# A change to a kernel

A Trainium2 kernel in Tile for eight cores. Each change is traced through the code before it is run; then its result is given, and at the end why.

## The inputs

From the reference program:

~~~python
D_MODEL = 1024
BATCH = 1
SEQ = 2048
DEPTH = 1
GRID_W = 64
CTX_LEN = 256
D_MIX = D_MODEL
D_CONF = D_MIX // 4
D_SC = D_MIX // 4
GLA_HEADS = 4
GLA_DK = D_MIX // 4 // GLA_HEADS
GLA_DV = D_MIX // 2 // GLA_HEADS
GLA_RANK = 16
GLA_TAU = 16.0
GLA_CHUNK = 32
CONF_K = 31
SC_K = 3
N_EXPERTS = 16
EC_FACTOR = 2
D_EXPERT = D_MODEL
EPS = 1e-6
CONF_IN = 2 * D_CONF
GLA_QK = GLA_HEADS * GLA_DK
GLA_V = GLA_HEADS * GLA_DV
SC_IN = 3 * D_SC
OFF_Q = CONF_IN
OFF_K = OFF_Q + GLA_QK
OFF_V = OFF_K + GLA_QK
OFF_AF = OFF_V + GLA_V
OFF_AB = OFF_AF + GLA_RANK
OFF_R = OFF_AB + GLA_RANK
OFF_SC = OFF_R + GLA_V
D_IN = OFF_SC + SC_IN
SPLITS = [OFF_Q, OFF_K, OFF_V, OFF_AF, OFF_AB, OFF_R, OFF_SC]
kernel_name = 'hybrid_conformer_gla_shortconv_ec_moe_dit'
~~~

The reference program's inputs, by name, type and shape, before any split over the cores:

~~~text
x: bfloat16 [1, 2048, 1024]
c: bfloat16 [1, 1024]
ctx: bfloat16 [1, 256, 1024]
c_ctx: bfloat16 [1024]
ada_w: bfloat16 [1, 1024, 6144]
ada_b: bfloat16 [1, 6144]
norm1_w: bfloat16 [1, 1024]
norm2_w: bfloat16 [1, 1024]
w_in: bfloat16 [1, 1024, 2848]
conf_dw_w: bfloat16 [1, 31, 256]
conf_dw_b: bfloat16 [1, 256]
conf_ln_w: bfloat16 [1, 256]
conf_ln_b: bfloat16 [1, 256]
gla_wa_f: bfloat16 [1, 16, 256]
gla_ba_f: bfloat16 [1, 256]
gla_wa_b: bfloat16 [1, 16, 256]
gla_ba_b: bfloat16 [1, 256]
gla_gn_w: bfloat16 [1, 512]
sc_w: bfloat16 [1, 3, 256]
sc_b: bfloat16 [1, 256]
w_out: bfloat16 [1, 1024, 1024]
router_w: bfloat16 [1, 1024, 16]
exp_w1: bfloat16 [1, 16, 1024, 1024]
exp_w3: bfloat16 [1, 16, 1024, 1024]
exp_w2: bfloat16 [1, 16, 1024, 1024]
final_norm_w: bfloat16 [1024]
~~~

## The kernel

This version passes the check below. Parts that the changes do not touch are left out, as marked.

~~~python
import numpy as np
import ml_dtypes
import concourse.bass as bass
from concourse import mybir
from concourse.libnrt import PhysicalAddress, get_dma_mask_from_physical, logical_to_physical_core_id
BF = mybir.dt.bfloat16
F16 = mybir.dt.float16
F32 = mybir.dt.float32
I32 = mybir.dt.int32
U32 = mybir.dt.uint32
A = mybir.AluOpType
AF = mybir.ActivationFunctionType
AX = mybir.AxisListType
P = 128
D = 1024
KT = 8
SEQ = 2048
TOK = 256
CAP = 256
WIN = 64
EPS = 1e-6
GROUPS = [list(range(8))]
O_Q, O_K, O_V, O_AF, O_R, O_SC, D_IN = 512, 768, 1024, 1536, 1568, 2080, 2848
def input_shard_spec():
    ax = ("core_a", "core_b", "hbm")
    return {
        "ada_w": (None, None, ax),
        "exp_w1": (None, ax, None, None),
        "exp_w3": (None, ax, None, None),
        "exp_w2": (None, ax, None, None),
    }
def _pid_table():
    rows = np.zeros((8, 170), np.float32)
    for r in range(8):
# ... lines 35 to 55 left out
    return rows
def _mask34():
    m = np.zeros((8, 96), np.float32)
    for r in range(8):
        f, b = float(r < 4), float(r >= 4)
        m[r, 0:16] = f
        m[r, 16:32] = b
        m[r, 32] = f
        m[r, 33] = b
        m[r, 64:96] = m[r, 0:32]
    return m
def kernel(tc, ins, outs):
    nc = tc.nc
    V, S, G, T, SY = nc.vector, nc.scalar, nc.gpsimd, nc.tensor, nc.sync
# ... lines 70 to 72 left out
    eye = np.eye(P, dtype=np.float32)
# ... lines 74 to 77 left out
    cb = np.concatenate([eye, wd, trl, blk, np.tile(np.arange(256)[None, :], (P, 1))], 1).astype(bf)
# ... lines 79 to 103 left out
    modr = nc.dram_tensor("modr", [8, P], F32)
    h2_all = nc.dram_tensor("h2_all", [SEQ, D], F16)
    ysend = [nc.dram_tensor("ysend%d" % e, [8 * WIN, D if e == 0 else D // 2], BF) for e in range(3)]
    def allgather(dst, src, pattern, local=False):
        with tc.collective(replica_groups=GROUPS, shared_outs=[dst], sems=1) as cc:
            (rv,) = cc.sems
            inc = cc.remote_dma_broadcast_einops(dst, src, remote_sem=rv, repeat=pattern)
            cc.wait_inc(rv, inc, acquire=[dst])
    def alltoall(dst, src, pattern):
        with tc.collective(replica_groups=GROUPS, shared_outs=[dst], sems=1) as cc:
            (rv,) = cc.sems
            inc = cc.remote_dma_broadcast_einops(dst, src, remote_sem=rv, rearrange=pattern)
            cc.wait_inc(rv, inc, acquire=[dst])
    with tc.sbuf_pool(name="const", bufs=1) as cp, tc.sbuf_pool(name="big", bufs=1) as wp, \
            tc.sbuf_pool(name="keep", bufs=1) as kp:
        cbt = cp.tile([P, 4 * P + 256], BF, name="cbt")
        ident = cbt[:, 0:P]
# ... lines 121 to 123 left out
        iota = cbt[:, 4 * P:4 * P + 256]
        par = cp.tile([P, P], BF, name="par")
        par2 = cp.tile([P, P], BF, name="par2")
        pidt = cp.tile([P, 170], F32, name="pidt")
        ltm = cp.tile([P, 2 * P], I32, name="ltm")
        cft = cp.tile([P, 8], F32, name="cft")
        selt = cp.tile([6, P + 2], BF, name="selt")
        tvt = cp.tile([P, 16, 3], BF, name="tvt")
        d0t = cp.tile([P, 64], F32, name="d0t")
        ones2 = cp.tile([P, 256], BF, name="ones2")
        ones = ones2[:, 0:P]
        onef = cp.tile([P, P], F32, name="onef")
        eps = cp.tile([P, 1], F32, name="eps")
        one1 = cp.tile([P, 1], F32, name="one1")
        epso = cp.tile([P, 1], F32, name="epso")
        zrow = cp.tile([P, D], BF, name="zrow")
        dum = cp.tile([P, 1], F32, name="dum")
        M5b = kp.tile([P, D], F32, name="M5b")
        FNb = kp.tile([P, D], BF, name="FNb")
        rw = kp.tile([P, KT, 16], BF, name="rw")
        with tc.sbuf_pool(name="mix", bufs=1) as mp, tc.psum_pool(name="ps1", bufs=1) as pp:
            def ps():
                return pp.tile([P, 512], F32, name="mm", tag="mm", bufs=4)
            def pstr(dt=F16):
                return pp.tile([P, 1024], dt, name="tr", tag="tr", bufs=2)
            tc_ms = tc.manual_schedule(engines={mybir.EngineType.PE, mybir.EngineType.Activation, mybir.EngineType.DVE, mybir.EngineType.SP, mybir.EngineType.Pool})
            tc_ms.__enter__()
            adat = wp.tile([P, KT, 768], BF, name="adat", offset=49152)
            xt = mp.tile([P, 2, D], BF, name="xt", tag="t_sc")
            xh = mp.tile([2, D], BF, name="xh", tag="t_xh")
            cx = mp.tile([P, 2, D], BF, name="cx", tag="t_cx")
            xsrc = ins["x"][0]
            winA = wp.tile([P, KT, 1056], BF, name="winA", offset=0)
# ... lines 157 to 178 left out
            wap = mp.tile([96, 4, P], BF, name="wap")
            wac = mp.tile([96, 64], BF, name="wac")
            wac2 = mp.tile([96, 2, 64], BF, name="wac2")
            m34 = mp.tile([96, 1], F32, name="m34")
            aT = mp.tile([96, 512], F16, name="aT")
            Pp = mp.tile([P, 5, 257], F32, name="Pp")
# ... lines 185 to 199 left out
            parT = cp.tile([P, P], F32, name="parT")
            idf16 = cp.tile([P, P], F16, name="idf16")
            idf32 = cp.tile([P, P], F32, name="idf32")
            ss = mp.tile([P, 5], F32, name="ss")
# ... lines 204 to 207 left out
            sT = mp.tile([P, 16], F32, name="sT")
            S.activation(out=sT[:], in_=parT[:, 0:16], func=AF.Silu)
            S.preload_act_table_set("natural_log_exp_and_others")
            shl = mp.tile([P, 4, 8], BF, name="shl")
# ... lines 212 to 222 left out
            msb = mp.tile([P, 6, 2], F32, name="msb")
            mtmp = mp.tile([P, 6, 2], F32, name="mtmp")
# ... lines 225 to 227 left out
            mall = cp.tile([P, 8, 6, 2], F32, name="mall")
            allgather(mall[:], msb[:], "R p q c -> S p R q c")
            winC = wp.tile([P, KT, 512], BF, name="winC", offset=16896)
            winR = wp.tile([P, KT, 512], BF, name="winR", offset=25088)
            winS = wp.tile([P, KT, 768], BF, name="winS", offset=33280)
            wck = mp.tile([P, KT, 2, 64], BF, name="wck", tag="t_wck")
            wcv = mp.tile([P, KT, P], BF, name="wcv", tag="t_wcv")
# ... lines 235 to 258 left out
            xT = kp.tile([P, KT, 258], BF, name="xT", tag="xT")
            rs = mp.tile([P, 5], F32, name="rs")
            junk = wp.tile([P, D], BF, name="junk", offset=71680)
            junk2 = wp.tile([P, D], BF, name="junk2", offset=73728)
# ... lines 263 to 266 left out
            S.activation(out=rs[:, 0:3], in_=rs[:, 0:3], func=AF.Exp, scale=-0.5)
            def xtrans(k2):
                t = pstr(BF)
                for u in range(2):
                    k = 2 * k2 + u
                    for i in range(2):
                        T.transpose(t[:, u * 258 + i * P:u * 258 + (i + 1) * P], xt[:, i, k * P:(k + 1) * P], ident)
                    T.transpose(t[:, u * 258 + 256:u * 258 + 258], xh[0:2, k * P:(k + 1) * P], ident[0:2, 0:2])
                o_ = xT[:, 2 * k2:2 * k2 + 2, :].rearrange("p a n -> p (a n)")
                if k2 < 2:
                    S.activation(out=o_, in_=t[:, 0:516], func=AF.Copy)
                else:
                    V.tensor_copy(o_, t[:, 0:516])
# ... lines 280 to 287 left out
            dgr = wp.tile([P, 2, 3, P], BF, name="dgr", offset=65536 + 4096)
# ... lines 289 to 292 left out
            rsb = mp.tile([P, 1024], F32, name="rsb", tag="tB")
# ... lines 294 to 301 left out
            ssc = mp.tile([P, 2], F32, name="ssc")
            S.activation(out=junk[:], in_=cx[:, 0, :], func=AF.Square, accum_out=ssc[:, 0:1])
            xrt = mp.tile([P, KT * 258], F32, name="xr", tag="tX")
            xr = xrt[:].rearrange("p (k n) -> p k n", k=KT)
            def xrm(E, k2):
                E.tensor_tensor(out=xr[:, 2 * k2:2 * k2 + 2, :], in0=xT[:, 2 * k2:2 * k2 + 2, :], in1=rsb[:, 0:258].unsqueeze(1).to_broadcast([P, 2, 258]), op=A.mult)
            xrm(G, 1)
            xrm(V, 0)
            mod = cp.tile([P, 48, 2], F32, name="mod")
            V.tensor_tensor(out=mod[:], in0=mall[:].rearrange("p r q c -> p (r q) c"),
                            in1=parT[:, 32:80].unsqueeze(2).to_broadcast([P, 48, 2]), op=A.add)
            g1 = cp.tile([P, 8, 2], F32, name="g1")
            V.scalar_tensor_tensor(out=g1[:], in0=mod[:, 8:16, :], scalar=1.0,
                                   in1=parT[:, 16:24].unsqueeze(2).to_broadcast([P, 8, 2]), op0=A.add, op1=A.mult)
            xrm(G, 3)
            xrm(V, 2)
            cxn = wp.tile([P, 2, D], F16, name="cxn", offset=65536)
# ... lines 319 to 321 left out
            hT = mp.tile([P, 2, KT, 258], F16, name="hT")
            hcT = mp.tile([P, KT, 256], F16, name="hcT", tag="t_hc")
            hxt = mp.tile([P, 1024], F32, name="hxt", tag="tC")
# ... lines 325 to 333 left out
            for i in range(2):
                G.tensor_scalar(out=cxn[:, i, :], in0=cx[:, i, :], scalar1=ssc[:, i:i + 1], scalar2=None, op0=A.mult)
            def proj(o_, w_, cols, n=256):
                for k in range(2 * KT):
                    T.matmul(o_, lhsT=w_[:, k // 2, cols], rhs=hT[:, k % 2, k // 2, 0:n], start=(k == 0), stop=(k == 2 * KT - 1))
# ... lines 339 to 345 left out
            lea = wp.tile([P, 5, 256], F32, name="lea", offset=57088)
            pz4 = pp.tile([P, 4, 256], F32, name="pz4", tag="oT", bufs=1)
            for dp in range(4):
                T.matmul(pz4[:, dp, :], lhsT=wap[:, dp, :], rhs=aT[:, 0:256], start=True, stop=True)
            qf = mp.tile([P, 2, 256], F32, name="qf")
            kf = mp.tile([P, 2, 256], F32, name="kf")
            qk16 = mp.tile([P, 2, 2, 256], F16, name="qk16")
            q16, k16 = qk16[:, 0, :, :], qk16[:, 1, :, :]
            def qkout(pr, pq_, pk_):
                S.activation(out=qf[:, pr, :], in_=pq_, func=AF.Copy, scale=0.125 / 64)
                S.activation(out=kf[:, pr, :], in_=pk_, func=AF.Copy)
                V.tensor_copy(qk16[:, 0, pr, :], qf[:, pr, :])
                V.tensor_copy(qk16[:, 1, pr, :], kf[:, pr, :])
# ... lines 359 to 363 left out
            for k4 in range(2):
# ... lines 365 to 368 left out
                ctt.append(t)
            def scan(dp, zsrc):
                V.scalar_tensor_tensor(out=lea[:, dp, :], in0=zsrc, scalar=0.0, in1=lea[:, dp, :], op0=A.min, op1=A.subtract)
                lr = lea[:, dp, ::-1] if dp in (2, 3) else lea[:, dp, :]
                V.tensor_tensor_scan(out=Pp[:, dp, 1:257], data0=ones2[:], data1=lr, initial=0.0, op0=A.mult, op1=A.add)
# ... lines 374 to 376 left out
            dT = mp.tile([P, 4, 256], F32, name="dT", tag="tA")
            V.tensor_tensor(out=dT[:], in0=Pm, in1=Pp[:, 0:4, 256:257].to_broadcast([P, 4, 256]), op=A.subtract)
            for k in range(KT):
                S.activation(out=hcT[:, k, :], in_=ctt[k // 4][:, (k % 4) * 256:(k % 4 + 1) * 256], func=AF.Identity, scale=g1[:, k, 1:2], bias=mod[:, k, 1:2])
            pq1 = ps()
            proj(pq1[:, 0:256], winA, slice(P, 2 * P))
            proj(pq1[:, 256:512], winA, slice(256 + P, 256 + 2 * P))
            vt = mp.tile([P, 2, 512], F16, name="vt")
            pvs = []
            def vproj(tt):
                pv = ps()
                for k in range(2 * KT):
                    T.matmul(pv[:], lhsT=hT[:, k % 2, k // 2, tt * P:(tt + 1) * P], rhs=winA[:, k // 2, O_V - O_Q:O_V - O_Q + 512], start=(k == 0), stop=(k == 2 * KT - 1))
                pvs.append(pv)
# ... lines 391 to 395 left out
            par2T = cp.tile([P, 80], F32, name="par2T")
# ... lines 397 to 399 left out
            cdg = [wp.tile([P, 31, P], BF, name="cdg%d" % ct, offset=(86016, 49152)[ct]) for ct in range(2)]
            cwt = mp.tile([P, 2, 31], F32, name="cwt")
            G.memset(zrow[:], 0.0)
            zp = mp.tile([P, 2, 4, 94], F16, name="zp")
# ... lines 404 to 408 left out
            gsb = mp.tile([P, 4], F32, name="gsb")
            V.tensor_copy(gsb[:], Pp[:, 0:4, 256])
            gall = mp.tile([P, 8, 4], F32, name="gall")
# ... lines 412 to 423 left out
            Pm = Pp[:, 0:4, 1:257]
            def dmul(out_f, k_f, e_f, out_b, k_b, e_b):
                V.tensor_tensor(out=out_f, in0=k_f, in1=e_f, op=A.mult)
                V.tensor_tensor(out=out_b, in0=k_b, in1=e_b, op=A.mult)
            kk = mp.tile([P, 4, 640], F16, name="kk")
            ek = wp.tile([P, 4, 640], F16, name="ek", offset=65536)
            eo = wp.tile([P, 4, 448], F16, name="eo", offset=65536 + 5120)
            S.activation(out=ek[:, :, 384:640], in_=dT[:], func=AF.Exp, scale=-1.0 / 16)
            ec1 = wp.tile([P, 256], F32, name="ec1", offset=62208)
# ... lines 433 to 435 left out
            ec2 = wp.tile([P, 256], F32, name="ec2", offset=63232)
# ... lines 437 to 447 left out
            kcT = mp.tile([P, 256], F16, name="kcT")
            V.tensor_tensor(out=kcT[:], in0=pk[:, 0:256], in1=ec2[:], op=A.mult)
            vc = mp.tile([P, 2, P], F16, name="vc")
            V.tensor_copy(vc[:], pv[:, 0:256].rearrange("p (t v) -> p t v", t=2))
            kt_tok = wp.tile([P, 2, 5, P], F16, name="kt_tok", offset=45568)
# ... lines 453 to 458 left out
            usb = mp.tile([P, 5, P], F16, name="usb", tag="t_xh")
            uall = wp.tile([P, 8, 5, P], F16, name="uall", offset=75776)
# ... lines 461 to 473 left out
            allgather(uall[:], usb[:], "R p d v -> S p R d v")
            def conf(ct):
                pc = ps()
                proj(pc[:, 256:512], winC, slice(256 + ct * P, 256 + (ct + 1) * P))
                proj(pc[:, 0:256], winC, slice(ct * P, (ct + 1) * P))
                return pc
            pcs = [conf(0), conf(1)]
            dkt = mp.tile([P, KT * 258], F32, name="dk", tag="tX")
# ... lines 482 to 487 left out
            dq = mp.tile([P, 4, 256], F32, name="dq", tag="tB")
            V.tensor_tensor(out=dq[:, :, 0:192].rearrange("p a (i n) -> p a i n", i=3), in0=Pm[:, :, 64:256].rearrange("p a (i n) -> p a i n", i=3),
                            in1=Pp[:, 0:4, 64:256:64].unsqueeze(3).to_broadcast([P, 4, 3, 64]), op=A.subtract)
            dd = mp.tile([P, 4, 256], F32, name="dd", tag="tC")
# ... lines 492 to 495 left out
            edq = wp.tile([P, 4, 256], F32, name="edq", offset=93952)
            edk = mp.tile([P, 4, 256], F32, name="edk", tag="tA")
# ... lines 498 to 500 left out
            cw = mp.tile([P, 4, 9, 8], F32, name="cw")
# ... lines 502 to 505 left out
            cl = mp.tile([P, 4, 9], F32, name="cl")
# ... lines 507 to 511 left out
            for ct in range(2):
                sg_ = wp.tile([P, 256], F32, name="sg_%d" % ct, offset=64256)
# ... lines 514 to 516 left out
            mixT = mp.tile([P, KT, 256], F16, name="mixT", tag="t_hc")
            def shortconv(ct):
# ... lines 519 to 521 left out
                cg = wp.tile([P, 258], F32, name="cg%d" % ct, offset=45568)
                S.activation(out=cg[:], in_=pg[:, 0:258], func=AF.Copy)
                zs = wp.tile([P, 258], F32, name="zs%d" % ct, offset=46656)
# ... lines 525 to 528 left out
                acc = wp.tile([P, 256], F32, name="acc%d" % ct, offset=47744)
# ... lines 530 to 534 left out
            qo = wp.tile([P, 4, 2, 256], F16, name="qo", offset=8192)
            qd = wp.tile([P, 4, 2, 256], F32, name="qd", offset=0)
            kd = wp.tile([P, 4, 256], F32, name="kd", offset=12288)
            qst = mp.tile([P, 4, 256], F16, name="qst")
# ... lines 539 to 553 left out
            dg = wp.tile([P, 36, P], F16, name="dg", offset=65536)
            G.tensor_tensor(out=dg[:], in0=ident.unsqueeze(1).to_broadcast([P, 36, P]),
                            in1=cl[:].rearrange("p a b -> p (a b)").unsqueeze(2).to_broadcast([P, 36, P]), op=A.mult)
            pcv = pp.tile([P, 512], F32, name="pcv", tag="tr", bufs=2)
# ... lines 558 to 561 left out
            zc = mp.tile([P, 2, 256], F32, name="zc", tag="t_wck")
            zcb = wp.tile([P, 2, 256], F16, name="zcb", offset=23872)
# ... lines 564 to 566 left out
            oT = pp.tile([P, 4, 256], F32, name="oT", tag="oT", bufs=1)
            sc = mp.tile([P, 2, 2, 2, 256], F16, name="sc", tag="t_sc")
            def scores(pr):
                so = [ps(), ps()]
                sd = pp.tile([P, 512], F32, name="sd", tag="tr", bufs=2)
# ... lines 572 to 609 left out
            wo = wp.tile([P, KT, D], BF, name="wo", offset=49152)
            SY.dma_start(out=wo[:], in_=ins["w_out"][0].rearrange("(k p) n -> p k n", p=P))
            ew = {}
            def expert_load(e, i, off, after=None):
                nm = ("exp_w1", "exp_w3", "exp_w2")[i]
                t = wp.tile([P, KT, D], BF, name="%s_%d" % (nm, e), offset=off)
                if after is not None:
                    G.tensor_copy(t[0:1, 0, 0:1], after)
                SY.dma_start(out=t[:], in_=ins[nm][0, e].rearrange("(k p) n -> p k n", p=P))
                ew[e, i] = t
            for e in range(3):
                w_ = D if e == 0 else D // 2
                SY.dma_start(out=ysend[e][:, :].rearrange("(b p) d -> p b d", p=P),
                             in_=zrow[:, 0:w_].unsqueeze(1).to_broadcast([P, 4, w_]))
# ... lines 624 to 629 left out
            zsq = mp.tile([P, 2, 256], BF, name="zsq")
            S.activation(out=zsq[:], in_=zc[:], func=AF.Square)
            uctx = mp.tile([P, 4, P], F16, name="uctx", tag="t_uc")
# ... lines 633 to 641 left out
            sin = mp.tile([P, 2, 4, P], F16, name="sin")
# ... lines 643 to 646 left out
            rg = mp.tile([P, 4, 256], F16, name="rg", tag="t_wcv")
            def rproj(rr):
                pr_ = ps()
                for i in range(2):
                    proj(pr_[:, i * 256:(i + 1) * 256], winR, slice((2 * rr + i) * P, (2 * rr + i + 1) * P))
                return pr_
            prs = [rproj(0)]
            S.preload_act_table_set("natural_log_exp_and_others")
            osq = mp.tile([P, 4, 256], F16, name="osq", tag="t_xh")
# ... lines 656 to 665 left out
            rso5 = mp.tile([P, 5, 256], F32, name="rso5")
# ... lines 667 to 677 left out
            m5s = mp.tile([8, P], F32, name="m5s")
# ... lines 679 to 697 left out
            for rr in range(2):
                hs2 = slice(2 * rr, 2 * rr + 2)
                S.activation(out=rg[:, hs2, :].rearrange("p a n -> p (a n)"), in_=prs[rr][:], func=AF.Silu)
                V.tensor_tensor(out=mixT[:, 2 + 2 * rr:4 + 2 * rr, :], in0=rg[:, hs2, :], in1=rso[:, hs2, :], op=A.mult)
            S.preload_act_table_set("natural_log_exp_and_others")
            x1t = kp.tile([P, KT, 256], F32, name="x1T")
            xsq = mp.tile([P, KT, 256], BF, name="xsq", tag="t_sc")
            g2 = cp.tile([P, 8], F32, name="g2")
            V.scalar_tensor_tensor(out=g2[:], in0=mod[:, 32:40, 0], scalar=1.0, in1=parT[:, 24:32], op0=A.add, op1=A.mult)
            x1g = mp.tile([P, KT * 258], F32, name="x1g", tag="tX")
            pys = [ps() for _ in range(4)]
            for kg in ((0, 1, 6, 7), (2, 3, 4, 5)):
                for dt2 in range(4):
                    py = pys[dt2]
                    for u in range(2):
                        dt_ = 2 * dt2 + u
                        for k in kg:
                            T.matmul(py[:, u * 256:(u + 1) * 256], lhsT=wo[:, k, dt_ * P:(dt_ + 1) * P], rhs=mixT[:, k, :],
                                     start=(k == 0 and u == 0), stop=True, skip_group_check=True)
                    if kg[0] == 2:
                        for u in range(2):
                            dt_ = 2 * dt2 + u
                            V.scalar_tensor_tensor(out=x1t[:, dt_, :], in0=py[:, u * 256:(u + 1) * 256], scalar=mod[:, 16 + dt_, 0:1], in1=xT[:, dt_, 0:256], op0=A.mult, op1=A.add)
                        S.activation(out=xsq[:, 2 * dt2:2 * dt2 + 2, :], in_=x1t[:, 2 * dt2:2 * dt2 + 2, :], func=AF.Square)
            pss = ps()
            for k in range(KT):
                T.matmul(pss[:, 0:256], lhsT=ones, rhs=xsq[:, k, :], start=(k == 0), stop=(k == KT - 1))
            rs2 = mp.tile([P, 1024], F32, name="rs2", tag="tA")[:, 0:256]
            S.activation(out=rs2, in_=pss[:, 0:256], func=AF.Ln, scale=1.0 / D, bias=eps[:])
            S.activation(out=rs2, in_=rs2, func=AF.Exp, scale=-0.5)
            h2T = kp.tile([P, KT, 258], F16, name="h2T", tag="xT")
            plT = pp.tile([P, 512], F32, name="mm", tag="mm", bufs=4)
# ... lines 730 to 736 left out
            aff = kp.tile([P, 2, 16], F32, name="aff")
            plv = plT[:, 0:32].rearrange("p (t e) -> p t e", t=2)
            fes = mp.tile([P, 1024], F32, name="fes", tag="tB")
            mx, sm = fes[:, 0:2], fes[:, 2:4]
            rmv = fes[:, 32:64].rearrange("p (t s e) -> p t s e", t=2, e=2)
            V.tensor_reduce(out=mx, in_=plv, axis=AX.X, op=A.max)
            V.tensor_tensor(out=aff[:], in0=plv, in1=mx.unsqueeze(2).to_broadcast([P, 2, 16]), op=A.subtract)
            S.activation(out=aff[:], in_=aff[:], func=AF.Exp)
            V.tensor_reduce(out=sm, in_=aff[:], axis=AX.X, op=A.add)
            V.reciprocal(out=sm, in_=sm)
            V.tensor_tensor(out=aff[:], in0=aff[:], in1=sm.unsqueeze(2).to_broadcast([P, 2, 16]), op=A.mult)
            a3 = mp.tile([P, 2, 8, 3, 2], BF, name="a3", tag="t_xh")
            afv = aff[:].rearrange("p t (s e) -> p t s e", e=2)
            V.tensor_copy(a3[:, :, :, 0, :], afv)
            V.tensor_tensor(out=rmv, in0=afv, in1=a3[:, :, :, 0, :], op=A.subtract)
            V.tensor_copy(a3[:, :, :, 1, :], rmv)
            V.tensor_tensor(out=rmv, in0=rmv, in1=a3[:, :, :, 1, :], op=A.subtract)
            V.tensor_copy(a3[:, :, :, 2, :], rmv)
            a3T = mp.tile([48, 256], BF, name="a3T", tag="t_uc")
# ... lines 756 to 759 left out
            row6 = wp.tile([6, 8, 256], BF, name="row6", offset=49152)
            h2 = wp.tile([P, 2, D], F16, name="h2", offset=53248)
            alltoall(row6[:], a3T[:], "R (S c) t -> S c R t")
            for tt in range(2):
# ... lines 764 to 766 left out
                S.activation(out=h2[:, tt, :], in_=t[:], func=AF.Copy)
            allgather(h2_all[:, :].rearrange("(r t p) d -> p r t d", r=8, t=2), h2[:], "R p t d -> S p R t d")
            tc_ms.__exit__(None, None, None)
        expert_load(1, 0, 65536)
        expert_load(1, 1, 81920)
        with tc.sbuf_pool(name="moe", bufs=1) as mp, tc.sbuf_pool(name="moew", bufs=2) as m2:
            slots = mp.tile([P, 4, 4], F32, name="slots")
            pT = mp.tile([P, 2, 4, 256], BF, name="pT")
            x1 = mp.tile([P, 2, D], F32, name="x1")
            with tc.psum_pool(name="ps2", bufs=1) as pp:
                def ps():
                    return pp.tile([P, 512], F32, name="mm", tag="mm", bufs=2)
                def pstr(dt=F16):
                    return pp.tile([P, 1024], dt, name="tr", tag="tr", bufs=2)
                tc_m2 = tc.manual_schedule(engines={mybir.EngineType.PE, mybir.EngineType.Activation, mybir.EngineType.DVE})
                tc_m2.__enter__()
                def x1_tok(tt, hf):
                    px1 = ps()
                    for k in range(4):
                        T.matmul(px1[:, k * P:(k + 1) * P], lhsT=x1t[:, hf * 4 + k, tt * P:(tt + 1) * P], rhs=idf32[:], start=True, stop=True)
                    return x1[:, tt, hf * 512:(hf + 1) * 512], px1
# ... lines 788 to 791 left out
                Atj = mp.tile([P, 2, 16], F32, name="Atj")
                V.tensor_copy(Atj[:], pA[:, 0:32].rearrange("p (j e) -> p e j", e=2))
                big = [pp.tile([P, 1024], F32, name="big%d" % i, tag="big%d" % i, bufs=1) for i in range(2)]
                for q in range(4):
                    T.matmul(big[q // 2][:, (q % 2) * 512:(q % 2 + 1) * 512], lhsT=selt[:, 0:P], rhs=row6[:, 2 * q:2 * q + 2, :].rearrange("p r t -> p (r t)"), start=True, stop=True)
                lo = mp.tile([P, 1], F32, name="lo")
                base = mp.tile([P, 1], F32, name="base")
                thr = mp.tile([P, 1], I32, name="thr")
                cnt = mp.tile([P, 1], F32, name="cnt")
                flg = mp.tile([P, 1], BF, name="flg")
                V.memset(lo[:], 0.0)
                cj = mp.tile([P, 1024], BF, name="cj", tag="t_ob")
                ca = mp.tile([P, 1024], BF, name="ca", tag="t_j2")
                sga = mp.tile([P, 1], F32, name="sga")
                V.tensor_scalar(out=thr[:], in0=cft[:, 1:2], scalar1=float(1 << 24), scalar2=None, op0=A.mult)
                for ps_i in range(4):
# ... lines 808 to 816 left out
                    pend = x1_tok(ps_i // 2, ps_i % 2)
                    V.tensor_scalar(out=lo[:], in0=lo[:], scalar1=-st, scalar2=None, op0=A.add)
                    V.scalar_tensor_tensor(out=lo[:], in0=pn[:, 0:1], scalar=st, in1=lo[:], op0=A.mult, op1=A.add)
                    if ps_i < 3:
                        V.scalar_tensor_tensor(out=thr[:], in0=cft[:, 1:2], scalar=st / 64, in1=lo[:], op0=A.mult, op1=A.add)
                S.activation(out=pend[0], in_=pend[1][:], func=AF.Copy)
                lo2 = mp.tile([P, 2], F32, name="lo2")
                V.tensor_scalar(out=lo2[:], in0=cft[:, 2:4], scalar1=lo[:], scalar2=None, op0=A.mult)
                pt_ = ps()
                T.matmul(pt_[:, 0:2], lhsT=onef[:], rhs=lo2[:], start=True, stop=True)
                th = mp.tile([P, 2, 2], I32, name="th")
                V.tensor_copy(th[:, 0, :], pt_[:, 0:2])
                V.tensor_scalar(out=th[:, 1, :], in0=pt_[:, 0:2], scalar1=64.0, scalar2=None, op0=A.add)
                mk = mp.tile([P, 2, 2, 16], BF, name="mk")
                mge = mp.tile([P, 2, 16], BF, name="mge")
# ... lines 832 to 838 left out
                inc = mp.tile([P, 4, 16], F32, name="inc")
                incf = inc[:].rearrange("p a j -> p (a j)")
                V.tensor_tensor_scan(out=incf, data0=d0t[:], data1=pc_[:, 64:128], initial=0.0, op0=A.mult, op1=A.add)
                need = mp.tile([P, 2], F32, name="need")
                V.tensor_scalar(out=need[:], in0=inc[:, 0:2, 15], scalar1=-1.0, scalar2=float(CAP), op0=A.mult, op1=A.add)
                V.tensor_scalar(out=need[:], in0=need[:], scalar1=0.0, scalar2=None, op0=A.max)
                off = mp.tile([P, 4, 16], F32, name="off")
                V.tensor_tensor(out=off[:].rearrange("p a j -> p (a j)"), in0=incf, in1=pc_[:, 64:128], op=A.subtract)
                pos = mp.tile([P, 4, 16], F32, name="pos")
                V.tensor_tensor(out=pos[:].rearrange("p a j -> p (a j)"), in0=off[:].rearrange("p a j -> p (a j)"), in1=pc_[:, 0:64], op=A.add)
                nb = need[:].unsqueeze(2).to_broadcast([P, 2, 16])
                sel_ = mp.tile([P, 2, 16], F32, name="sel_")
# ... lines 851 to 857 left out
                slm = mp.tile([P, 2, 16], F32, name="slm")
                V.scalar_tensor_tensor(out=slm[:], in0=pos[:, 0:2, :], scalar=1.0, in1=sel_[:], op0=A.add, op1=A.mult)
                V.tensor_scalar(out=slm[:], in0=slm[:], scalar1=-1.0, scalar2=None, op0=A.add)
                lp = mp.tile([P, 2, 16], F32, name="lp")
# ... lines 862 to 865 left out
                lps = mp.tile([P, 8, 2, 2], BF, name="lps")
                V.tensor_scalar(out=lps[:].rearrange("p s t e -> p e s t"), in0=lp[:].rearrange("p e (s t) -> p e s t", t=2), scalar1=-1.0, scalar2=None, op0=A.add)
                hi_ = mp.tile([P, 2, 16], F32, name="hi_")
                V.tensor_scalar(out=hi_[:], in0=slm[:], scalar1=float(P), scalar2=None, op0=A.is_ge)
                V.scalar_tensor_tensor(out=slm[:], in0=hi_[:], scalar=-float(P), in1=slm[:], op0=A.mult, op1=A.add)
                tv4 = mp.tile([P, 2, 16, 2, 4], BF, name="tv4")
                tvl = mp.tile([P, 2, 16, 4], BF, name="tvl")
# ... lines 873 to 878 left out
                idx = mp.tile([P, 4], U32, name="idx")
                dst = mp.tile([P, 4], U32, name="dst")
                dsf = mp.tile([P, 4, 2], F32, name="dsf")
                xss = []
                for e in range(2):
                    oh = mp.tile([P, 16, P], BF, name="oh%d" % e, tag="t_oh", bufs=2)
# ... lines 885 to 891 left out
                    for s_ in range(2 * e, 2 * e + 2):
                        xs = m2.tile([P, D], F16, name="xs", bufs=4)
                        G.indirect_dma_start(out=xs[:], out_offset=None, in_=h2_all[:, :],
                                             in_offset=bass.IndirectOffsetOnAxis(ap=idx[:, s_:s_ + 1], axis=0))
                        xss.append(xs)
                V.tensor_scalar(out=dsf[:, :, 0], in0=slots[:, :, 2], scalar1=float(WIN), scalar2=-1.0, op0=A.mult, op1=A.add)
                V.tensor_tensor(out=dsf[:, :, 0], in0=dsf[:, :, 0], in1=slots[:, :, 3], op=A.add)
                V.tensor_scalar(out=dsf[:, :, 1], in0=slots[:, :, 3], scalar1=float(WIN), scalar2=65536.0, op0=A.is_gt, op1=A.mult)
                V.tensor_tensor(out=dst[:], in0=dsf[:, :, 0], in1=dsf[:, :, 1], op=A.add)
                lpr = mp.tile([P, 8, 2, 2], BF, name="lpr")
                alltoall(lpr[:], lps[:], "R p S t e -> S p R t e")
                tc_m2.__exit__(None, None, None)
                xsT = mp.tile([P, KT, 512], F16, name="xsT")
            with tc.psum_pool(name="ps3", bufs=1) as pp:
                tc_m3 = tc.manual_schedule(engines={mybir.EngineType.PE, mybir.EngineType.Activation, mybir.EngineType.DVE})
                tc_m3.__enter__()
                S.activation(out=dum[:], in_=slots[:, 3, 0:1], func=AF.Silu, scale=0.0)
                def xst(e):
                    for u in range(2):
                        s_ = 2 * e + u
                        t = pp.tile([P, 1024], F16, name="tr", tag="tr", bufs=2)
                        for k in range(KT):
                            T.transpose(t[:, k * P:(k + 1) * P], xss[s_][:, k * P:(k + 1) * P], idf16[:])
                        tv_ = t[:].rearrange("p (k n) -> p k n", k=KT)
                        if u:
                            V.tensor_copy(xsT[:, :, s_ * P:(s_ + 1) * P], tv_)
                        else:
                            S.activation(out=xsT[:, :, s_ * P:(s_ + 1) * P], in_=tv_, func=AF.Copy)
                pqs, lfs = {}, {}
                def combine_pq(tt, e):
                    if e == 0:
                        pqs[tt] = m2.tile([P, 2, 4, 8, 16], BF, name="pq", bufs=1)
                        lfs[tt] = m2.tile([P, 8, 2], F32, name="lf")
                        V.tensor_copy(lfs[tt][:], lpr[:, :, tt, :])
                    pq, lf = pqs[tt], lfs[tt]
                    V.tensor_tensor(out=pq[:, e].rearrange("p h r l -> p r h l"), in0=iota[:, 0:WIN].rearrange("p (h l) -> p h l", h=4).unsqueeze(1).to_broadcast([P, 8, 4, 16]),
                                    in1=lf[:, :, e].unsqueeze(2).unsqueeze(3).to_broadcast([P, 8, 4, 16]), op=A.is_equal)
                    V.tensor_tensor(out=pq[:, e], in0=pq[:, e], in1=aff[:, tt, e:16:2].unsqueeze(1).unsqueeze(3).to_broadcast([P, 4, 8, 16]), op=A.mult)
                def combine_pT(tt):
                    t = pp.tile([P, 1024], BF, name="tr", tag="tr", bufs=2)
                    for e in range(2):
                        for h in range(4):
                            T.transpose(t[:, (4 * e + h) * P:(4 * e + h + 1) * P], pqs[tt][:, e, h, :, :].rearrange("p r l -> p (r l)"), ident)
                    V.tensor_copy(pT[:, :, :, tt * P:(tt + 1) * P], t[:].rearrange("p (e h n) -> p e h n", e=2, h=4))
                ew1, ew3, ew2 = [[ew.get((e, i)) for e in range(2)] for i in range(3)]
                yr = [mp.tile([P, 4, D], BF, name="yr0", tag="t_yr0")]
                yh = [mp.tile([P, 4, D // 2], BF, name="yh%d" % hf) for hf in range(2)]
                xst(0)
                for e in range(2):
                    hid = m2.tile([P, KT, 256], BF, name="hid")
                    for f in range(KT):
                        if e == 0 and f == 4:
                            xst(1)
                            expert_load(1, 2, 49152, after=xsT[0:1, 0, 384:385])
# ... lines 946 to 948 left out
                        ph = pp.tile([P, 512], F32, name="ph", tag="ph", bufs=3)
# ... lines 950 to 953 left out
                        sl = m2.tile([P, 256], BF, name="sl")
# ... lines 955 to 958 left out
                    def down(s_, hf, o_):
                        py = pp.tile([P, 512], F32, name="py", tag="py", bufs=2)
                        for f in range(KT):
                            T.matmul(py[:], lhsT=hid[:, f, s_ * P:(s_ + 1) * P], rhs=ew2[e][:, f, hf * 512:(hf + 1) * 512],
                                     start=(f == 0), stop=(f == KT - 1))
                        V.tensor_tensor(out=o_, in0=py[:], in1=M5b[:, hf * 512:(hf + 1) * 512], op=A.mult)
                    def scatter(q, s_, i_):
                        G.indirect_dma_start(out=ysend[q][:, :], out_offset=bass.IndirectOffsetOnAxis(ap=dst[:, e * 2 + s_:e * 2 + s_ + 1], axis=0),
                                             in_=i_, in_offset=None, bounds_check=8 * WIN - 1, oob_is_err=False)
                    def send(q, o_):
                        alltoall(o_, ysend[q][:, :].rearrange("(s h l) d -> s h l d", s=8, h=4), "R S h l d -> S (R l) h d")
                    if e == 0:
                        for s_ in range(2):
                            ys = m2.tile([P, D], BF, name="ys")
                            for hf in range(2):
                                down(s_, hf, ys[:, hf * 512:(hf + 1) * 512])
                            scatter(0, s_, ys[:])
                        send(0, yr[0][:])
                    else:
                        for hf in range(2):
                            for s_ in range(2):
                                ys = m2.tile([P, D], BF, name="ys")
                                down(s_, hf, ys[:, 0:512])
                                scatter(1 + hf, s_, ys[:, 0:512])
                            send(1 + hf, yh[hf][:])
                S.preload_act_table_set("natural_log_exp_and_others")
                acc = [pp.tile([P, 512], F32, name="ph", tag="ph", bufs=3) for _ in range(3)] + [pp.tile([P, 512], F32, name="py", tag="py", bufs=2)]
                for e in range(2):
                    for hf in range(2):
                        for tt in range(2):
                            for h in range(4):
                                T.matmul(acc[2 * tt + hf][:], lhsT=pT[:, e, h, tt * P:(tt + 1) * P], rhs=yh[hf][:, h, :] if e else yr[0][:, h, hf * 512:(hf + 1) * 512],
                                         start=(e == 0 and h == 0), stop=(e == 1 and h == 3), skip_group_check=True)
                ob = mp.tile([P, 2, D], BF, name="ob", tag="t_ob")
                xf = wp.tile([P, 2, D], F32, name="xf", offset=32768)
                osb = [[wp.tile([P, 4, D], BF, name="osb%d%d" % (tt, g), offset=16384 * tt + 8192 * g) for g in range(2)] for tt in range(2)]
                ss = mp.tile([P, 2, 2], F32, name="ss3")
                rs = mp.tile([P, 2], F32, name="rs3")
                for tt in range(2):
                    junk = mp.tile([P, D], F32, name="junk2", tag="t_j2")
# ... lines 999 to 1035 left out
~~~

## The check

Each version is built for the chip and then run in the instruction-level simulator with its race detector on. The run must end, and the outputs must be finite and agree with the reference within bounds. A version can fail by a data race, a semaphore race, a deadlock, NaN or inf, wrong values, a read of memory that it has not written, or a refusal by the build. The simulator fills memory that was never written with NaN and refuses most reads of bytes that still belong to an earlier tile. Tile gives a tile its slot at its first write; tiles of one tag take their slots in the order in which the code first writes them, while other ready work may be reordered; a deadlock over slots is found when the kernel is built.

## Change 1, to the kernel above

~~~diff
--- before.py
+++ after.py
@@ -18,6 +18,8 @@
 TOK = 256
 CAP = 256
 WIN = 64
+HW = WIN // 16
+OVF = CAP - WIN
 EPS = 1e-6
 GROUPS = [list(range(8))]
 O_Q, O_K, O_V, O_AF, O_R, O_SC, D_IN = 512, 768, 1024, 1536, 1568, 2080, 2848
@@ -104,6 +106,8 @@
     modr = nc.dram_tensor("modr", [8, P], F32)
     h2_all = nc.dram_tensor("h2_all", [SEQ, D], F16)
     ysend = [nc.dram_tensor("ysend%d" % e, [8 * WIN, D if e == 0 else D // 2], BF) for e in range(3)]
+    ovf = [nc.dram_tensor("ovf%d" % e, [8 * OVF, D], BF) for e in range(2)]
+    ovr = [nc.dram_tensor("ovr%d" % e, [8 * OVF, D], BF) for e in range(2)]
     def allgather(dst, src, pattern, local=False):
         with tc.collective(replica_groups=GROUPS, shared_outs=[dst], sems=1) as cc:
             (rv,) = cc.sems
@@ -620,7 +624,7 @@
             for e in range(3):
                 w_ = D if e == 0 else D // 2
                 SY.dma_start(out=ysend[e][:, :].rearrange("(b p) d -> p b d", p=P),
-                             in_=zrow[:, 0:w_].unsqueeze(1).to_broadcast([P, 4, w_]))
+                             in_=zrow[:, 0:w_].unsqueeze(1).to_broadcast([P, HW, w_]))
             expert_load(0, 0, 0)
             pmu = ps()
             for ct in range(2):
@@ -771,7 +775,7 @@
         expert_load(1, 1, 81920)
         with tc.sbuf_pool(name="moe", bufs=1) as mp, tc.sbuf_pool(name="moew", bufs=2) as m2:
             slots = mp.tile([P, 4, 4], F32, name="slots")
-            pT = mp.tile([P, 2, 4, 256], BF, name="pT")
+            pT = mp.tile([P, 2, HW, 256], BF, name="pT")
             x1 = mp.tile([P, 2, D], F32, name="x1")
             with tc.psum_pool(name="ps2", bufs=1) as pp:
                 def ps():
@@ -898,8 +902,16 @@
                 V.tensor_tensor(out=dsf[:, :, 0], in0=dsf[:, :, 0], in1=slots[:, :, 3], op=A.add)
                 V.tensor_scalar(out=dsf[:, :, 1], in0=slots[:, :, 3], scalar1=float(WIN), scalar2=65536.0, op0=A.is_gt, op1=A.mult)
                 V.tensor_tensor(out=dst[:], in0=dsf[:, :, 0], in1=dsf[:, :, 1], op=A.add)
+                cn = mp.tile([1, 2, 8], F32, name="cn")
+                cmx = mp.tile([1, 1], F32, name="cmx")
+                call = mp.tile([1, 8], F32, name="call")
+                cmi = mp.tile([1, 1], I32, name="cmi")
+                V.tensor_tensor(out=cn[:, :, 0:7], in0=off[0:1, 0:2, 2:16:2], in1=off[0:1, 0:2, 0:14:2], op=A.subtract)
+                V.tensor_scalar(out=cn[:, :, 7:8], in0=off[0:1, 0:2, 14:15], scalar1=-1.0, scalar2=float(CAP), op0=A.mult, op1=A.add)
+                V.tensor_reduce(out=cmx[:], in_=cn[:].rearrange("p e r -> p (e r)"), axis=AX.X, op=A.max)
                 lpr = mp.tile([P, 8, 2, 2], BF, name="lpr")
                 alltoall(lpr[:], lps[:], "R p S t e -> S p R t e")
+                allgather(call[:], cmx[:], "R p n -> S p (R n)")
                 tc_m2.__exit__(None, None, None)
                 xsT = mp.tile([P, KT, 512], F16, name="xsT")
             with tc.psum_pool(name="ps3", bufs=1) as pp:
@@ -920,22 +932,23 @@
                 pqs, lfs = {}, {}
                 def combine_pq(tt, e):
                     if e == 0:
-                        pqs[tt] = m2.tile([P, 2, 4, 8, 16], BF, name="pq", bufs=1)
+                        pqs[tt] = m2.tile([P, 2, HW, 8, 16], BF, name="pq", bufs=1)
                         lfs[tt] = m2.tile([P, 8, 2], F32, name="lf")
                         V.tensor_copy(lfs[tt][:], lpr[:, :, tt, :])
                     pq, lf = pqs[tt], lfs[tt]
-                    V.tensor_tensor(out=pq[:, e].rearrange("p h r l -> p r h l"), in0=iota[:, 0:WIN].rearrange("p (h l) -> p h l", h=4).unsqueeze(1).to_broadcast([P, 8, 4, 16]),
-                                    in1=lf[:, :, e].unsqueeze(2).unsqueeze(3).to_broadcast([P, 8, 4, 16]), op=A.is_equal)
-                    V.tensor_tensor(out=pq[:, e], in0=pq[:, e], in1=aff[:, tt, e:16:2].unsqueeze(1).unsqueeze(3).to_broadcast([P, 4, 8, 16]), op=A.mult)
+                    V.tensor_tensor(out=pq[:, e].rearrange("p h r l -> p r h l"), in0=iota[:, 0:WIN].rearrange("p (h l) -> p h l", h=HW).unsqueeze(1).to_broadcast([P, 8, HW, 16]),
+                                    in1=lf[:, :, e].unsqueeze(2).unsqueeze(3).to_broadcast([P, 8, HW, 16]), op=A.is_equal)
+                    V.tensor_tensor(out=pq[:, e], in0=pq[:, e], in1=aff[:, tt, e:16:2].unsqueeze(1).unsqueeze(3).to_broadcast([P, HW, 8, 16]), op=A.mult)
                 def combine_pT(tt):
                     t = pp.tile([P, 1024], BF, name="tr", tag="tr", bufs=2)
                     for e in range(2):
-                        for h in range(4):
-                            T.transpose(t[:, (4 * e + h) * P:(4 * e + h + 1) * P], pqs[tt][:, e, h, :, :].rearrange("p r l -> p (r l)"), ident)
-                    V.tensor_copy(pT[:, :, :, tt * P:(tt + 1) * P], t[:].rearrange("p (e h n) -> p e h n", e=2, h=4))
+                        for h in range(HW):
+                            T.transpose(t[:, (HW * e + h) * P:(HW * e + h + 1) * P], pqs[tt][:, e, h, :, :].rearrange("p r l -> p (r l)"), ident)
+                    V.tensor_copy(pT[:, :, :, tt * P:(tt + 1) * P], t[:, 0:2 * HW * P].rearrange("p (e h n) -> p e h n", e=2, h=HW))
                 ew1, ew3, ew2 = [[ew.get((e, i)) for e in range(2)] for i in range(3)]
-                yr = [mp.tile([P, 4, D], BF, name="yr0", tag="t_yr0")]
-                yh = [mp.tile([P, 4, D // 2], BF, name="yh%d" % hf) for hf in range(2)]
+                yr = [mp.tile([P, HW, D], BF, name="yr0", tag="t_yr0")]
+                yh = [mp.tile([P, HW, D // 2], BF, name="yh%d" % hf) for hf in range(2)]
+                ysk = [[mp.tile([P, D], BF, name="ys0%d" % s_) for s_ in range(2)], [wp.tile([P, D], BF, name="ys1%d" % s_, offset=45056 + 2048 * s_) for s_ in range(2)]]
                 xst(0)
                 for e in range(2):
                     hid = m2.tile([P, KT, 256], BF, name="hid")
@@ -966,10 +979,10 @@
                         G.indirect_dma_start(out=ysend[q][:, :], out_offset=bass.IndirectOffsetOnAxis(ap=dst[:, e * 2 + s_:e * 2 + s_ + 1], axis=0),
                                              in_=i_, in_offset=None, bounds_check=8 * WIN - 1, oob_is_err=False)
                     def send(q, o_):
-                        alltoall(o_, ysend[q][:, :].rearrange("(s h l) d -> s h l d", s=8, h=4), "R S h l d -> S (R l) h d")
+                        alltoall(o_, ysend[q][:, :].rearrange("(s h l) d -> s h l d", s=8, h=HW), "R S h l d -> S (R l) h d")
                     if e == 0:
                         for s_ in range(2):
-                            ys = m2.tile([P, D], BF, name="ys")
+                            ys = ysk[0][s_]
                             for hf in range(2):
                                 down(s_, hf, ys[:, hf * 512:(hf + 1) * 512])
                             scatter(0, s_, ys[:])
@@ -977,18 +990,52 @@
                     else:
                         for hf in range(2):
                             for s_ in range(2):
-                                ys = m2.tile([P, D], BF, name="ys")
-                                down(s_, hf, ys[:, 0:512])
-                                scatter(1 + hf, s_, ys[:, 0:512])
+                                ys = ysk[1][s_][:, hf * 512:(hf + 1) * 512]
+                                down(s_, hf, ys)
+                                scatter(1 + hf, s_, ys)
                             send(1 + hf, yh[hf][:])
+                V.tensor_reduce(out=cmi[:], in_=call[:], axis=AX.X, op=A.max)
+                most = nc.values_load(cmi[0:1, 0:1], min_val=0, max_val=CAP)
+                with tc.If(most > WIN):
+                    of = mp.tile([P, 2, 32], F32, name="of")
+                    od = mp.tile([P, 4], U32, name="od")
+                    gi = mp.tile([P, 32], U32, name="gi")
+                    V.tensor_scalar(out=of[:, 0, 0:4], in0=slots[:, :, 3], scalar1=float(WIN), scalar2=65536.0, op0=A.is_le, op1=A.mult)
+                    V.scalar_tensor_tensor(out=of[:, 0, 0:4], in0=slots[:, :, 2], scalar=float(OVF), in1=of[:, 0, 0:4], op0=A.mult, op1=A.add)
+                    V.scalar_tensor_tensor(out=of[:, 0, 0:4], in0=slots[:, :, 3], scalar=float(-WIN - 1), in1=of[:, 0, 0:4], op0=A.add, op1=A.add)
+                    V.tensor_scalar(out=of[:, 0, 0:4], in0=of[:, 0, 0:4], scalar1=0.0, scalar2=None, op0=A.max)
+                    V.tensor_copy(od[:], of[:, 0, 0:4])
+                    lpv = lpr[:].rearrange("p r t e -> p r (t e)")
+                    o0 = of[:, 0, :].rearrange("p (r q) -> p r q", r=8)
+                    o1 = of[:, 1, :].rearrange("p (r q) -> p r q", r=8)
+                    V.tensor_copy(o0, lpv)
+                    V.tensor_scalar(out=o1, in0=o0, scalar1=float(WIN), scalar2=65536.0, op0=A.is_lt, op1=A.mult)
+                    V.scalar_tensor_tensor(out=o1, in0=tvt[:, 0:16:2, 2].unsqueeze(2).to_broadcast([P, 8, 4]), scalar=float(OVF), in1=o1, op0=A.mult, op1=A.add)
+                    V.scalar_tensor_tensor(out=o1, in0=o0, scalar=float(-WIN), in1=o1, op0=A.add, op1=A.add)
+                    V.tensor_scalar(out=o1, in0=o1, scalar1=0.0, scalar2=None, op0=A.max)
+                    V.tensor_copy(gi[:], of[:, 1, :])
+                    for e in range(2):
+                        SY.dma_start(out=ovf[e][:, :].rearrange("(b p) d -> p b d", p=P), in_=zrow[:].unsqueeze(1).to_broadcast([P, 8 * OVF // P, D]))
+                        for s_ in range(2):
+                            G.indirect_dma_start(out=ovf[e][:, :], out_offset=bass.IndirectOffsetOnAxis(ap=od[:, 2 * e + s_:2 * e + s_ + 1], axis=0),
+                                                 in_=ysk[e][s_][:], in_offset=None, bounds_check=8 * OVF - 1, oob_is_err=False)
+                        alltoall(ovr[e][:, :].rearrange("(r w) d -> w r d", r=8), ovf[e][:, :], "R (S w) d -> S w R d")
+                        for r in range(8):
+                            for tt in range(2):
+                                gr = wp.tile([P, D], BF, name="gr%d%d%d" % (e, r, tt), offset=40960 + 2048 * tt)
+                                V.memset(gr[:], 0.0)
+                                c_ = 4 * r + 2 * tt + e
+                                G.indirect_dma_start(out=gr[:], out_offset=None, in_=ovr[e][:, :],
+                                                     in_offset=bass.IndirectOffsetOnAxis(ap=gi[:, c_:c_ + 1], axis=0), bounds_check=8 * OVF - 1, oob_is_err=False)
+                                V.scalar_tensor_tensor(out=x1[:, tt, :], in0=gr[:], scalar=aff[:, tt, 2 * r + e:2 * r + e + 1], in1=x1[:, tt, :], op0=A.mult, op1=A.add)
                 S.preload_act_table_set("natural_log_exp_and_others")
                 acc = [pp.tile([P, 512], F32, name="ph", tag="ph", bufs=3) for _ in range(3)] + [pp.tile([P, 512], F32, name="py", tag="py", bufs=2)]
                 for e in range(2):
                     for hf in range(2):
                         for tt in range(2):
-                            for h in range(4):
+                            for h in range(HW):
                                 T.matmul(acc[2 * tt + hf][:], lhsT=pT[:, e, h, tt * P:(tt + 1) * P], rhs=yh[hf][:, h, :] if e else yr[0][:, h, hf * 512:(hf + 1) * 512],
-                                         start=(e == 0 and h == 0), stop=(e == 1 and h == 3), skip_group_check=True)
+                                         start=(e == 0 and h == 0), stop=(e == 1 and h == HW - 1), skip_group_check=True)
                 ob = mp.tile([P, 2, D], BF, name="ob", tag="t_ob")
                 xf = wp.tile([P, 2, D], F32, name="xf", offset=32768)
                 osb = [[wp.tile([P, 4, D], BF, name="osb%d%d" % (tt, g), offset=16384 * tt + 8192 * g) for g in range(2)] for tt in range(2)]
~~~

### Trace

1. Hunks in order.
 - Constants: HW = 64//16 = 4, OVF = 256−64 = 192.
 - DRAM `ovf`, `ovr`: two each, [1536, 1024] BF.
 - `ysend` zero fill and `pT`: 4 becomes HW.
 - Before the end of `tc_m2`: `cn`, `cmx`, `call`, `cmi` (pool "moe"), three Vector instructions, one added `allgather`.
 - `combine_pq`, `combine_pT`, `yr`, `yh`, `send`: 4 becomes HW.
 - `ysk`: two tiles in "moe", two in "big" at 45056 and 47104. The `m2` tag "ys" goes away.
 - A register load and a `tc.If` holding scatter, exchange, gather and an add into `x1`.
 - Final matmul loop: 4 becomes HW.

2. HW substitutions. `t[:, 0:2 * HW * P]` is 0:1024, the whole tile. `pq` is [P,2,4,8,16] as before, and the matmul stops at h == 3. `ysend` has 512 rows, 4 blocks of 128. Every number is unchanged.

3. Is `cn` legal and fully written? `off[0:1, 0:2, 2:16:2]` takes j = 2,4..14, seven items; `0:14:2` takes 0,2..12, seven items. Each difference is the count of one source core's two tiles. Column 7 is 256 − off[14]. All 16 values per row are written before `tensor_reduce`. `off` is written on all 128 partitions from `incf` and `pc_`, so partition 0 holds data. Whether lines 851 to 857 bring `off` up to the final selection is not printed. If they do not, a count moves by the few window elements and only the branch decision is affected. All operands lie in SBUF, and both tensor inputs start at partition 0.

4. Do all cores decide alike? `allgather(call[:], cmx[:], "R p n -> S p (R n)")` puts eight values in [1,8] on each core, and `cmi` is the maximum of all eight. Every core sees the same `most`, so the `alltoall` inside the branch is entered by all or by none. `wait_inc` acquires `call`, and the reduce follows it. The counts lie in 0..256, within `max_val=CAP`. Each collective takes its own `sems=1`, so the new one's `rv` is not that of the preceding `alltoall`.

5. `ysk[1]` bytes: does 45056..49152 belong to someone? The printed neighbours include `xf` at 32768..40960, `osb` at 0..32768, `expert_load(1, 2, 49152)` from 49152, and (1,0) from 65536. Expert 0's loads after `expert_load(0, 0, 0)` are left out; if (0,2) sits at 32768..49152, it overlaps. Its readers are the `down` matmuls of e = 0. `ysk[1][0]` is first written by `down` in e = 1, after those matmuls in PE order, and a tile gets its slot at first write. The Vector write also waits on its own e = 1 matmuls. No cycle forms: the old tile's release depends on nothing in e = 1.

6. `ysk` reuse. For e = 1, hf = 0 writes columns 0:512 of each tile and scatters them; hf = 1 writes 512:1024, disjoint columns. For e = 0 each tile is written once by two `down` calls. The old "ys" rotation made later writes wait for scatters; now no write lands on a byte already scattered, so that removed wait protected nothing that remains. Scatter source `ys` is [P,512], the same form as the earlier `ys[:, 0:512]`.

7. Space. Sums in bytes per partition, padded to 32: const about 10112, keep about 18848, big 98304 (the highest end, from 81920 + 16384), moe about 56256 and moew 23680 before the change, about 207200 in all. The change removes 4096 ("ys", 2 × 2048) and adds 4096 (`ys00`, `ys01`) plus cn 64, cmx 32, call 32, cmi 32, of 256, od 32, gi 128 = 576. The new figure is about 207776. Usable is about 208 KiB, leaving about 5000 less the small tiles on unprinted lines. The growth of 576 is small against that; the exact total cannot be formed.

8. Overflow scatter index. `dst` shows `slots` column 3 as local position + 1 (over WIN means out) and column 2 as the source rank. The new value is (c3 ≤ 64)·65536 + 192·c2 + c3 − 65. First case c3 = 65, c2 = 0 gives 0; last c3 = 256, c2 = 7 gives 1344 + 191 = 1535, the bound. For c3 = 64 it is at least 65535, so it is dropped. `od` is copied before `o0` overwrites `of[:, 0, :]`, and Tile orders that pair.

9. Gather index. `lpr[p, r, t, e]` flattens to r·4 + 2t + e, and `c_ = 4 * r + 2 * tt + e` agrees. The value is 192·rank + lp − 64, with lp < 64 pushed out of range. An unselected −1 also falls there. `tvt[:, 0:16:2, 2]` should be the rank 0..7; its filling is on left-out lines, but it must feed column 2 of `slots`. `ovr` is written as (r w) with r the sender, the same layout.

10. Does anything read unwritten bytes in the branch? `ovf` is zeroed by 12 blocks of 128 = 1536 rows before the scatters. `alltoall` fills all of `ovr`. `gr` is set to 0.0, so skipped rows read zero. `gr` lies at 40960..45056, clear of `xf` and `ysk[1]`; each new `gr` at one offset waits for the previous one's reader. `zrow`, `tvt`, `aff`, `lpr` and `slots` live in pools still open.

11. Values. `down` already multiplies by `M5b`, and `x1` gains gr·aff[2r+e], the same weighting `pq` applies. The window part keeps lp < 64 and the branch adds lp ≥ 64: no token is counted twice. With the branch not taken the arithmetic equals the earlier version.

12. Is `tc.If` inside `tc_m3` safe? The branch is scheduled as one unit, and the last statement of the e loop precedes it. PSUM tiles in use by `down` are finished by Vector before it, and `acc` is first written after it. The Trainium skill does not say how a collective behaves in a conditional, so that part is unresolved. `cmi` as I32 output of a max reduction involves no summing and the values are whole numbers, so precision is not lost.

13. Weighing. No race, stale read or wrong index follows from printed lines. The riskiest new accesses are `ysk[1]` over expert 0's old bytes, closed by PE order and slot at first write, and the collective under `tc.If`, closed as to agreement by the gathered maximum. Residual risk lies in a build refusal of the branch or in space. The forecast is a pass.

Verdict before the run: it passes the check (chance of passing: 70 in 100).

### Result

The version passed the check.

## Why change 1 passed

A near version produced NaN or inf:

~~~text
concourse.bass_interp.WorkerFailure: Worker process crashed during simulation: 1 (exit code 1), 2 (exit code 1), 4 (exit code 1), 6 (exit code 1), 8 (exit code 1)
Worker 1 raised bass_rust.NonfiniteError: ovf0 has 229376 nan elements, 100%
(The other workers' errors are in this exception's `raised`, and on stderr.)
~~~

From that version to this one (the hunks that bear on the fault; 9 others are left out):

~~~diff
--- before.py
+++ after.py
@@ -18,5 +18,5 @@
 TOK = 256
 CAP = 256
-WIN = 32
+WIN = 64
 HW = WIN // 16
 OVF = CAP - WIN
@@ -1030,4 +1016,5 @@
                     V.tensor_copy(gi[:], of[:, 1, :])
                     for e in range(2):
+                        SY.dma_start(out=ovf[e][:, :].rearrange("(b p) d -> p b d", p=P), in_=zrow[:].unsqueeze(1).to_broadcast([P, 8 * OVF // P, D]))
                         for s_ in range(2):
                             G.indirect_dma_start(out=ovf[e][:, :], out_offset=bass.IndirectOffsetOnAxis(ap=od[:, 2 * e + s_:2 * e + s_ + 1], axis=0),
~~~

The place that could break most easily is `ovf`. The indirect scatter writes only the rows of slots beyond the window, since `od` puts the others past `bounds_check=8 * OVF - 1`, while the `alltoall` sends all of `ovf[e]`.

The line that keeps this right is `SY.dma_start(out=ovf[e][:, :]...in_=zrow[:]...)`: 12 blocks of 128 = 1536 rows, ahead of the scatters.

The near version lacks that line and has `WIN = 32`, so `OVF` = 224. Its message counts 229376 NaN elements, 100%: exactly 224 × 1024, one destination's share of `ovf0`. Every element of it is NaN, so no row of that share had been written when the exchange read it: no slot of that sender overflowed towards that destination.

The message and the stated check (unwritten memory is NaN) decide the case. By the printed indices the gather takes only rows that a sender scattered, so those NaN rows would feed no sum.

`WIN = 64` differs as well, and no printed line shows that any count exceeds 64 here. Whether the passing run entered the branch is therefore unknown. No run of the fill without the wider window is shown.

On a chip. No chip run of this version is shown, and a pass in the simulator leaves that open.

The trace in hindsight. Step 10 covers the near version's fault: "`ovf` is zeroed by 12 blocks of 128 = 1536 rows before the scatters" is the line that the near version lacks. The recount agrees: 8 × 192 = 1536, the last scatter index is 1344 + 191 = 1535, and the space total is 207200 + 576 = 207776, with about 5000 left of about 208 KiB.

Step 13 ranked `ysk[1]` and the collective under `tc.If` above this place. Step 5's (0,2) placement is a guess, and steps 3 and 9 lean on left-out lines for `off` and `tvt`. The pass settles that the build accepts the branch and the space. Step 12's doubt is answered by a settled rule: `wait_inc` as called here inside the arm executes nothing, and the arm's dependents wait for that arm's count.

To carry over. When a scatter with dropped indices fills a DRAM buffer that a collective then sends whole, check that every row is written first, and that the test inputs actually enter the branch holding it.
